# A change to a kernel

A Trainium2 kernel in Tile for eight cores. Each change is traced through the code before it is run; then its result is given, and at the end why.

## The inputs

From the reference program:

~~~python
D_MODEL = 1024
BATCH = 1
SEQ = 256
DEPTH = 2
GRID_W = 64
CTX_LEN = 256
F_GROUPS = 4
F_DIM = 64
F_WIDTH = F_GROUPS * F_DIM
A_HEADS = 4
A_DH = 64
A_DV = 2 * A_DH
A_QK_WIDTH = A_HEADS * 2 * A_DH
A_WIDTH = A_HEADS * A_DV
Q_BLOCK = 128
ROPE_BASE = 10000.0
G_GROUPS = 4
G_DIM = 64
G_WIDTH = G_GROUPS * G_DIM
CHUNK = 128
MIX_WIDTH = F_WIDTH + A_WIDTH + G_WIDTH
IN_COLS = F_WIDTH + 2 * A_QK_WIDTH + A_WIDTH + 2 * G_WIDTH
COL_SPLITS = [F_WIDTH, F_WIDTH + A_QK_WIDTH, F_WIDTH + 2 * A_QK_WIDTH, F_WIDTH + 2 * A_QK_WIDTH + A_WIDTH]
N_EXPERTS = 16
N_EXPERT_GROUPS = 4
EXPERTS_PER_GROUP = N_EXPERTS // N_EXPERT_GROUPS
TOP_K = 2
D_EXPERT = 512
LN_EPS = 1e-5
RMS_EPS = 1e-5
DEEPNORM_ALPHA = (2 * DEPTH) ** 0.25
DEEPNORM_BETA = (8 * DEPTH) ** -0.25
kernel_name = "hybrid_fourier_diffattn_sgu_moe_dit"
_drawn_inputs = setup_float32
def setup_float32(seed: int = 0) -> dict:
    key = jax.random.key(0)
    ks = jax.random.split(key, 22)
    D = D_MODEL
    f32 = jnp.float32
    def nrm(k, shape, scale):
        return jax.random.normal(k, shape, f32) * scale
    return {
        "x": nrm(ks[0], (BATCH, SEQ, D), 1.0),
        "c": nrm(ks[1], (BATCH, D), 1.0),
        "ctx": nrm(ks[2], (BATCH, CTX_LEN, D), 1.0),
        "c_ctx": nrm(ks[3], (D,), 1.0),
        "w_ada": nrm(ks[4], (DEPTH, D, 6 * D), 0.5 * D ** -0.5),
        "b_ada": nrm(ks[5], (DEPTH, 6 * D), 0.02),
        "w_in": nrm(ks[6], (DEPTH, D, IN_COLS), D ** -0.5),
        "w_fourier": nrm(ks[7], (DEPTH, F_GROUPS, F_DIM, F_DIM), F_DIM ** -0.5),
        "diff_lambda": nrm(ks[8], (DEPTH, 4, A_DH), 0.1),
        "diff_subln": 1.0 + nrm(ks[9], (DEPTH, A_DV), 0.02),
        "sgu_ln_g": 1.0 + nrm(ks[10], (DEPTH, G_WIDTH), 0.02),
        "sgu_ln_b": nrm(ks[11], (DEPTH, G_WIDTH), 0.02),
        "sgu_w": nrm(ks[12], (DEPTH, G_GROUPS, CHUNK, CHUNK), CHUNK ** -0.5),
        "sgu_b": 1.0 + nrm(ks[13], (DEPTH, G_GROUPS, CHUNK), 0.02),
        "w_out": nrm(ks[14], (DEPTH, MIX_WIDTH, D), DEEPNORM_BETA * MIX_WIDTH ** -0.5),
        "ln_g": 1.0 + nrm(ks[15], (DEPTH, 2, D), 0.02),
        "ln_b": nrm(ks[16], (DEPTH, 2, D), 0.02),
        "w_router": nrm(ks[17], (D, N_EXPERTS), D ** -0.5),
        "router_bias": nrm(ks[18], (N_EXPERTS,), 0.01),
        "moe_w1": nrm(ks[19], (DEPTH, N_EXPERTS, D, D_EXPERT), D ** -0.5),
        "moe_w3": nrm(ks[20], (DEPTH, N_EXPERTS, D, D_EXPERT), D ** -0.5),
        "moe_w2": nrm(ks[21], (DEPTH, N_EXPERTS, D_EXPERT, D), DEEPNORM_BETA * D_EXPERT ** -0.5),
    }
def setup_float32(seed=0):
    import zlib
    import numpy as np
    out = dict(_drawn_inputs(seed))
    spreads = {}
    factors = {'b_ada': 2.833,
     'diff_lambda': 8.0,
     'diff_subln': 25.701,
     'sgu_ln_g': 44.147,
     'sgu_ln_b': 36.405,
     'sgu_b': 38.259}
    for name, (base, spread) in spreads.items():
        noise = np.random.default_rng([zlib.crc32(name.encode()), seed]).standard_normal(out[name].shape)
        drawn = base * np.exp(spread * noise) if base else spread * noise
        out[name] = jnp.asarray(drawn.astype(out[name].dtype))
    for name, factor in factors.items():
        out[name] = (out[name] * factor).astype(out[name].dtype)
    return out
def setup_inputs():
    return {k: jnp.asarray(v).astype(jnp.bfloat16) for k, v in setup_float32(0).items()}
~~~

## The kernel

This version passes the check below. Parts that the changes do not touch are left out, as marked.

~~~python
import math
import numpy as np
import ml_dtypes
from concourse import mybir
import concourse.bass as bass
F32 = mybir.dt.float32
BF = mybir.dt.bfloat16
A = mybir.AluOpType
AF = mybir.ActivationFunctionType
X = mybir.AxisListType.X
GROUPS = [list(range(8))]
ALPHA = 4.0 ** 0.25
LN_EPS = 1e-5
RMS_EPS = 1e-5
SHARD = ("core_a", "core_b", "hbm")
def input_shard_spec():
    return {
        "w_ada": (None, SHARD, None),
        "c": (None, SHARD),
        "c_ctx": (SHARD,),
        "moe_w1": (None, SHARD, None, None),
        "moe_w3": (None, SHARD, None, None),
        "moe_w2": (None, SHARD, None, None),
    }
def _consts():
# ... lines 26 to 37 left out
    one = np.ones((128, 128), np.float32)
# ... lines 39 to 47 left out
    dft = d4.transpose(3, 2, 0, 1, 4).reshape(2, 128, 512).astype(bf)
    inv = 10000.0 ** (-np.arange(0, 32, 2, dtype=np.float64) / 32)
    row = np.repeat(np.arange(4), 64)
    col = np.tile(np.arange(64), 4)
# ... lines 52 to 60 left out
    tab = np.zeros((2, 128, 768), np.float32)
# ... lines 62 to 68 left out
        same = (p[:, None] // T) == (p[None, :] // T)
# ... lines 70 to 73 left out
def kernel(tc, ins, outs):
    nc = tc.nc
    V, S, G, P = nc.vector, nc.scalar, nc.gpsimd, nc.tensor
# ... lines 77 to 80 left out
    tab_d = nc.inline_tensor(tab_np, name="ctab")
    pid = nc.partition_id()
    hh = pid // 2
    ss = pid % 2
    from contextlib import ExitStack
    es = ExitStack()
    cp = es.enter_context(tc.sbuf_pool(name="const", bufs=1))
    wp = es.enter_context(tc.sbuf_pool(name="wts", bufs=1))
    ap = es.enter_context(tc.sbuf_pool(name="act", bufs=1))
    pp = es.enter_context(tc.psum_pool(name="ps", bufs=4))
    sp = es.enter_context(tc.psum_pool(name="pss", bufs=1))
    tp = es.enter_context(tc.psum_pool(name="pst", bufs=2))
    def dma(out, in_, gate=None, q=None):
        d = (q or nc.sync).dma_start(out=out, in_=in_)
        if gate is not None:
            tc.add_manual_dep(d.ins, gate.ins.name,
                              mybir.DependencyInfo(mybir.DependencyClass.Sync, mybir.DependencyReason.DATA),
                              reason="bulk load behind an exchange")
        return d
    def sdma(out, in_):
        return dma(out, in_, q=nc.scalar)
    def mm(out, lhsT, rhs, start, stop):
        return P.matmul(out, lhsT, rhs, start=start, stop=stop)
    def interleaved(items):
        o, w, r = items[0][:3]
        first = mm(o, w, r, True, False)
        with tc.issue_after(first.ins):
            for i, it in enumerate(items[1:]):
                mm(it[0], it[1], it[2], False, i == len(items) - 2)
    def bank(dt=F32):
        return pp.tile([128, 512], F32, name="bank")
    S.preload_act_table_set("natural_log_exp_and_others")
    epsc = cp.tile([128, 1], F32, name="epsc")
    V.memset(epsc[:], LN_EPS)
    pk = cp.tile([128, 768], BF, name="pk")
    brow = cp.tile([96, 128], BF, name="brow")
    rows = cp.tile([66, 128], BF, name="rows")
    c2 = cp.tile([128, 2], BF, name="c2")
    def ada_load(l, parts, gate=None, t=None):
        t = t or wp.tile([128, 48, 128], BF, name="wada")
        for a, b in parts:
            dma(t[:, a:b].rearrange("p a f -> p (a f)"), ins["w_ada"][l, :, a * 128:b * 128], gate)
        return t
    wada0 = ada_load(0, [(0, 16)])
# ... lines 125 to 129 left out
    xr = ap.tile([128, 4, 1024], BF, name="xr", tag="b8", bufs=4)
    dma(xr[:, 0:2, :], ins["x"][0].rearrange("(c p) d -> p c d", p=128))
    def win_load(l):
        t = wp.tile([128, 8, 832], BF, name="win")
        w = ins["w_in"][l].rearrange("(a p) f -> p a f", p=128)
        def keys(gate=None):
            dma(t[:, :, 192:320], w[:, :, bass.ds(768 + hh * 128, 128)], gate)
        def rest(gate=None):
            dma(t[:, :, 64:192], w[:, :, bass.ds(256 + hh * 128, 128)], gate)
            dma(t[:, :, 448:704], w[:, :, 2048:2304], gate)
            dma(t[:, :, 704:832], w[:, :, bass.ds(1792 + ss * 128, 128)], gate)
            dma(t[:, :, 320:448], w[:, :, bass.ds(1280 + hh * 128, 128)], gate)
            dma(t[:, :, 0:64], w[:, :, bass.ds(hh * 64, 64)], gate)
        return t, keys, rest
    win0, win0_keys, win0_rest = win_load(0)
    tab = cp.tile([128, 768], F32, name="tab")
    cs = tab[:, 0:512].rearrange("p (k t) -> p k t", k=2)
    csq = tab[:, 512:768].rearrange("p (k t) -> p k t", k=2)
    def late_dma(out, in_):
        return dma(out, in_, gate_ms[0])
    xor_ = cp.tile([64, 1024], BF, name="xor_")
    def wout_load(l, gate):
        w = ins["w_out"][l]
        ta = wp.tile([128, 4, 1024], BF, name="woa")
        dma(ta[:], w[256:768, :].rearrange("(a p) f -> p a f", p=128), gate)
        ts = wp.tile([128, 2, 1024], BF, name="wos")
        dma(ts[:], w[768:1024, :].rearrange("(a p) f -> p a f", p=128), gate)
        tf = wp.tile([64, 4, 1024], BF, name="wof")
        dma(tf[:], w[0:256, :].rearrange("(a p) f -> p a f", p=64), gate)
        return ta, ts, tf
    def w1_load(l, e, gate):
        t = wp.tile([128, 8, 512], BF, name=f"w1_{e}")
        dma(t[:], ins["moe_w1"][l, e].rearrange("(a p) f -> p a f", p=128), gate)
        return t
    def w3_load(l, e, gate):
        t = wp.tile([128, 8, 512], BF, name=f"w3_{e}")
        dma(t[:], ins["moe_w3"][l, e].rearrange("(a p) f -> p a f", p=128), gate)
        return t
    def w2_load(l, e, gate):
        t = wp.tile([128, 4, 1024], BF, name=f"w2_{e}")
        dma(t[:], ins["moe_w2"][l, e].rearrange("(a p) f -> p a f", p=128), gate)
        return t
    def rsqrt(out, in_, eps):
        S.activation(out, in_, AF.Ln, bias=eps)
        S.activation(out, out, AF.Exp, scale=-0.5)
    cth = cp.tile([128, 2], F32, name="cth")
# ... lines 176 to 178 left out
    cact = cp.tile([128, 2], BF, name="cact")
    V.tensor_tensor(cact[:], cth[:], c2[:], A.mult)
    badaT = cp.tile([128, 96], F32, name="badaT")
    bada = badaT[:].rearrange("p (l m a) -> p l m a", l=2, m=6)
    prm = cp.tile([128, 66], F32, name="prm")
    lng = prm[:, 0:32].rearrange("p (l k a) -> p l k a", l=2, k=2)
    lnb = prm[:, 32:64].rearrange("p (l k a) -> p l k a", l=2, k=2)
    subl = cp.tile([128, 2], F32, name="subl")
    xown = ap.tile([128, 8, 64], F32, name="xown", tag="xown")
    def params():
        tps = tp.tile([128, 1024], BF, name="tps")
        P.transpose(tps[:, 0:66], rows[0:66, :], ident[0:66, 0:66])
        V.tensor_copy(prm[:], tps[:, 0:66])
        for l in range(2):
            li = 0.8 - 0.6 * math.exp(-0.3 * l)
            V.tensor_scalar(subl[:, l:l + 1], prm[:, 64 + l:65 + l], 1.0 - li, None, A.mult)
    def own_tokens():
        tps = tp.tile([128, 1024], BF, name="tps")
        for dt in range(8):
            P.transpose(tps[:, dt * 64:(dt + 1) * 64], xor_[:, dt * 128:(dt + 1) * 128], ident[0:64, 0:64])
        S.copy(xown[:].rearrange("p a t -> p (a t)"), tps[:, 0:512])
    gate_ms = [None]
    def mods_mm(l, wada, m0, m1):
        ps = bank()
        n = 8 * (m1 - m0)
        for i in range(n):
            mm(ps[:, i * 2:i * 2 + 2], wada[:, m0 * 8 + i, :], cact[:], True, True)
        ms = ap.tile([128, 96], F32, name="ms", bufs=2)
        gate_ms[0] = V.tensor_copy(ms[:, 0:2 * n], ps[:, 0:2 * n])
        return ms
    def mods_ag(ms, m0, m1):
        n = 16 * (m1 - m0)
        mr = ap.tile([128, 8, n], F32, name=f"mr{n}", **{32: dict(tag="u", bufs=2), 64: dict(tag="hf"), 96: dict(tag="xown")}[n])
        with tc.collective(replica_groups=GROUPS, shared_outs=[mr[:]], sems=1) as c:
            inc = c.remote_dma_broadcast_einops(mr[:], ms[:, 0:n], remote_sem=c.sems[0], repeat="R p f -> S p R f")
            c.wait_inc(c.sems[0], inc, acquire=[mr[:]])
        return mr
    mdt = [ap.tile([128, 6, 8, 2], F32, name=f"md{l}") for l in range(2)]
    def mods_sum(l, mr, m0, m1):
        md = mdt[l][:, m0:m1]
        V.tensor_reduce(md.rearrange("p m a s -> p (m a s)"), mr[:].rearrange("p r f -> p f r"), X, A.add)
        return V.tensor_tensor(md, md, bada[:, l, m0:m1].unsqueeze(3).to_broadcast([128, m1 - m0, 8, 2]), A.add)
    wsr = cp.tile([128, 2, 2, 128], BF, name="wsr")
    bsb = cp.tile([128, 2, 128], BF, name="bsb")
    gln = cp.tile([128, 2, 2, 128], BF, name="gln")
    wf = cp.tile([64, 2, 64], BF, name="wf")
    dft = cp.tile([128, 2, 2, 128], BF, name="dft")
    dlr = cp.tile([128, 2, 4, 64], BF, name="dlr")
    wrb = cp.tile([128, 8, 16], BF, name="wrb")
    rbb = cp.tile([128, 16], BF, name="rbb")
    disp = cp.tile([128, 6, 128], BF, name="disp")
    def late_loads():
        late_dma(xr[:, 2:4, :], ins["ctx"][0].rearrange("(c p) d -> p c d", p=128))
        win0_keys(gate_ms[0])
        win0_rest(gate_ms[0])
        late_dma(tab[:], tab_d[bass.ds(ss, 1), :, :].rearrange("o p f -> (o p) f"))
        late_dma(dlr[:].rearrange("p l k d -> p (l k d)"),
             ins["diff_lambda"][:, :, :].rearrange("l k d -> (l k d)").unsqueeze(0).to_broadcast([128, 512]))
        for l in range(2):
            late_dma(wsr[:, l], ins["sgu_w"][l, bass.ds(ss * 2, 2), :, :].rearrange("g q p -> q g p"))
        late_dma(gln[:, :, 0, :], ins["sgu_ln_g"][:, bass.ds(ss * 128, 128)].unsqueeze(0).to_broadcast([128, 2, 128]))
        late_dma(gln[:, :, 1, :], ins["sgu_ln_b"][:, bass.ds(ss * 128, 128)].unsqueeze(0).to_broadcast([128, 2, 128]))
        for gg in range(2):
            late_dma(bsb[gg * 64:(gg + 1) * 64, :, :],
                 ins["sgu_b"][:, bass.ds(ss * 2 + gg, 1), :].rearrange("l o q -> o l q").to_broadcast([64, 2, 128]))
        late_dma(wf[:], ins["w_fourier"][:, bass.ds(hh, 1), :, :].rearrange("l o c d -> (o c) l d"))
        late_dma(dft[:].rearrange("p k t n -> p (k t n)"), dft_d[bass.ds(ss, 1), :, :].rearrange("o p f -> (o p) f"))
        late_dma(wrb[:], ins["w_router"][:, :].rearrange("(a p) e -> p a e", p=128))
        late_dma(rbb[:], ins["router_bias"][:].unsqueeze(0).to_broadcast([128, 16]))
        late_dma(disp[:].rearrange("p a b -> p (a b)"), disp_d[:, :])
        late_dma(rows[0:32, :], ins["ln_g"][:, :, :].rearrange("l k (a p) -> (l k a) p", p=128))
        late_dma(rows[32:64, :], ins["ln_b"][:, :, :].rearrange("l k (a p) -> (l k a) p", p=128))
        late_dma(rows[64:66, :], ins["diff_subln"][:, :])
        ada_load(0, [(16, 48)], gate_ms[0], wada0)
        for st, nm_ in enumerate(("x", "ctx")):
            for c in range(2):
                late_dma(xor_[st * 32 + c * 16:st * 32 + (c + 1) * 16, :],
                         ins[nm_][0, bass.ds(pid * 16 + c * 128, 16), :])
    ms0 = mods_mm(0, wada0, 0, 2)
    late_loads()
    tps = tp.tile([128, 1024], BF, name="tps")
    P.transpose(tps[:, 0:96], brow[:], ident[0:96, 0:96])
    V.tensor_copy(badaT[:], tps[:, 0:96])
    mr0 = mods_ag(ms0, 0, 2)
    mods_sum(0, mr0, 0, 2)
    md0, md1 = mdt
    def derive(l, md):
        s1 = ap.tile([128, 8, 2], F32, name=f"s1_{l}")
        V.tensor_scalar(s1[:], md[:, 1], 1.0, None, A.add)
        s2 = ap.tile([128, 8, 2], F32, name=f"s2_{l}")
        V.tensor_scalar(s2[:], md[:, 4], 1.0, None, A.add)
        a2 = ap.tile([128, 8, 2], F32, name=f"a2_{l}")
        V.tensor_tensor(a2[:], s2[:], lng[:, l, 0, :].unsqueeze(2).to_broadcast([128, 8, 2]), A.mult)
        b2 = ap.tile([128, 8, 2], F32, name=f"b2_{l}")
        V.tensor_tensor(b2[:], s2[:], lnb[:, l, 0, :].unsqueeze(2).to_broadcast([128, 8, 2]), A.mult)
        V.tensor_tensor(b2[:], b2[:], md[:, 3], A.add)
        return s1, a2, b2
    s1_0 = ap.tile([128, 8, 2], F32, name="s1x")
    gate_m = V.tensor_scalar(s1_0[:], md0[:, 1], 1.0, None, A.add)
    wout0 = wout_load(0, gate_m)
    sh0 = md0[:, 0]
    hT = ap.tile([128, 8, 512], BF, name="hT", tag="b8", bufs=4)
    for st in range(2):
        for dp in range(2):
            tps = tp.tile([128, 1024], BF, name="tps")
            for d in range(4):
                for c in range(2):
                    P.transpose(tps[:, d * 256 + c * 128:d * 256 + (c + 1) * 128],
                                xr[:, st * 2 + c, (dp * 4 + d) * 128:(dp * 4 + d + 1) * 128], ident)
            for d in range(4):
                dt = dp * 4 + d
                o = hT[:, dt, st * 256:(st + 1) * 256]
                i = tps[:, d * 256:(d + 1) * 256]
                if d % 2:
                    S.activation(o, i, AF.Identity, bias=sh0[:, dt, st:st + 1], scale=s1_0[:, dt, st:st + 1])
                else:
                    V.tensor_scalar(o, i, s1_0[:, dt, st:st + 1], sh0[:, dt, st:st + 1], A.mult, A.add)
    nlam = cp.tile([128, 2], F32, name="nlam")
    ccw = cp.tile([64, 2, 128], BF, name="ccw")
    wsT = cp.tile([128, 2, 2, 128], BF, name="wsT")
    wrf = cp.tile([128, 8, 16], F32, name="wrf")
    rbf = cp.tile([128, 16], F32, name="rbf")
    def late_prep():
        dl2 = cp.tile([128, 2, 2, 64], F32, name="dl2")
# ... lines 303 to 305 left out
        dls = cp.tile([128, 4], F32, name="dls")
# ... lines 307 to 314 left out
    def prep_l(l):
        ps = bank()
        for k in range(2):
            mm(ps[0:64, k * 64:(k + 1) * 64], cc[0:64, k * 64:(k + 1) * 64], wf[:, l, :], True, True)
        S.copy(ccw[:, l, :], ps[0:64, 0:128])
        tps = tp.tile([128, 1024], BF, name="tps")
        for gg in range(2):
            P.transpose(tps[:, gg * 128:(gg + 1) * 128], wsr[:, l, gg, :], ident)
        S.copy(wsT[:, l].rearrange("p g q -> p (g q)"), tps[:, 0:256])
    def a2a(dst, src):
        with tc.collective(replica_groups=GROUPS, shared_outs=[dst], sems=1) as c:
            inc = c.remote_dma_broadcast_einops(dst, src, remote_sem=c.sems[0],
                                                rearrange="R p S f -> S p R f")
            c.wait_inc(c.sems[0], inc, acquire=[dst])
    def warm(rhs, n):
        wps = sp.tile([128, 512], F32, name="sps", bufs=2)
        for _ in range(n):
            mm(wps[:, 0:rhs.shape[-1]], ident, rhs, True, True)
    mid = {}
    def stage_a(l, win, hv, qsel, gsel, ns):
        fa = 16 * ns
        snd_a = ap.tile([128, 8, fa], BF, name=f"snda{l}", tag="snda")
        snd_s = ap.tile([128, 8, 16 + fa], BF, name=f"snds{l}", tag="snds")
        G.memset(snd_s[64:128, :, 16:16 + fa], 0.0)
        nq = 128 * ns
        with tc.manual_schedule(engines={mybir.EngineType.PE}):
            kps = bank()
            for dt in range(8):
                mm(kps[:], win[:, dt, 192:320], hv(dt, 0, 4), dt == 0, dt == 7)
            kT = ap.tile([128, 512], BF, name="kT")
            S.copy(kT[:], kps[:])
            qps = bank()
            for dt in range(8):
                mm(qps[:, 0:nq], win[:, dt, 64:192], qsel(dt), dt == 0, dt == 7)
            qT = ap.tile([128, 256], BF, name="qT")
            S.activation(qT[:, 0:nq], qps[:, 0:nq], AF.Copy, scale=0.125)
            rps = sp.tile([128, 512], F32, name="sps", bufs=2)
            rpq = sp.tile([128, 512], F32, name="sps", bufs=2)
# ... lines 353 to 359 left out
            t1 = ap.tile([128, 384], F32, name="rt1", tag="th", bufs=2)
            t2 = ap.tile([128, 384], F32, name="rt2", tag="th", bufs=2)
# ... lines 362 to 370 left out
            vb = ap.tile([128, 4, 128], BF, name="vb")
            for st in range(ns):
                nk = 512 if st == 0 else 256
                k0 = 0 if st == 0 else 256
                eb = ap.tile([128, 2, 512], BF, name=f"e{st}", tag=f"at{st}")
                ls = ap.tile([128, 2], F32, name=f"ls{st}")
                es = []
                for c in range(2):
                    sps = sp.tile([128, 512], F32, name="sps", bufs=2)
                    mm(sps[:, 0:nk], qT[c * 64:(c + 1) * 64, st * 128:(st + 1) * 128],
                       kT[c * 64:(c + 1) * 64, k0:k0 + nk], True, True)
                    nm = ap.tile([128, 1], F32, name=f"nm{st}{c}")
                    red = V.tensor_reduce(nm[:], sps[:, 0:nk], X, A.max, negate=True)
                    e = eb[:, c, :]
                    eact = S.activation(e[:, 0:nk], sps[:, 0:nk], AF.Exp, bias=nm[:], accum_out=ls[:, c:c + 1])
                    es.append(e)
                pieces.append((nk, k0, ls, es))
                if st == 0:
                    vps = bank()
                    if l == 0:
                        for ci in range(4):
                            for dt in range(8):
                                mm(vps[:, ci * 128:(ci + 1) * 128], hv(dt, ci, 1), win[:, dt, 320:448],
                                   dt == 0, dt == 7)
                        S.copy(vb[:].rearrange("p a b -> p (a b)"), vps[:])
                        with tc.issue_after(red.ins), tc.issue_after(eact.ins):
                            late_prep()
                    else:
                        for dt in range(8):
                            mm(vps[:], win[:, dt, 320:448], hv(dt, 0, 4), dt == 0, dt == 7)
                        vT = ap.tile([128, 512], BF, name="vT")
                        S.copy(vT[:], vps[:])
            for dt in range(8):
                mm(fps[0:64, 0:nf], win[:, dt, 0:64], hv(dt, 0, 2 * ns), dt == 0, dt == 7)
            if l == 0:
                with tc.issue_after(red.ins), tc.issue_after(eact.ins):
                    prep_l(0)
                    params()
            else:
                tps = tp.tile([128, 1024], BF, name="tps")
# ... lines 411 to 413 left out
            g2 = ap.tile([128, 384], F32, name="g2", tag="hf")
# ... lines 415 to 422 left out
            fT = ap.tile([64, 512], BF, name="fT")
            S.copy(fT[:, 0:nf], fps[0:64, 0:nf])
            aTs = []
            zps = zb = None
            for st, (nk, k0, ls, es) in enumerate(pieces):
                V.reciprocal(ls[:], ls[:])
                V.tensor_tensor(ls[:, 1:2], ls[:, 1:2], nlam[:, l:l + 1], A.mult)
                dg = ap.tile([128, 2, 128], BF, name=f"dg{st}", tag="sdg", bufs=2)
# ... lines 431 to 437 left out
                aT = ap.tile([128, 4, 128], BF, name=f"aT{st}", tag=["u", "g3"][st], bufs=2)
                if st == 0:
                    S.copy(aT[:, 0:2, :].rearrange("p a b -> p (a b)"), aps[:, 0:256])
                    V.tensor_copy(aT[:, 2:4, :].rearrange("p a b -> p (a b)"), aps[:, 256:512])
                    zps = bank()
                    for ci in range(2 * ns):
                        mm(zps[:, ci * 128:(ci + 1) * 128], fT[:, ci * 128:(ci + 1) * 128], ccw[:, l, :], True, True)
                    zb = ap.tile([128, 4, 128], BF, name="zb")
                    S.copy(zb[:, 0:2 * ns, :].rearrange("p a b -> p (a b)"), zps[:, 0:nf])
                else:
                    V.tensor_copy(aT[:, 0:2, :].rearrange("p a b -> p (a b)"), aps[:, 0:256])
                aTs.append((aT, nk // 128, k0 // 128))
            ops = bank()
            for st, (aT, n, o0) in enumerate(aTs):
                for kt in range(n):
                    mm(ops[:, st * 128:(st + 1) * 128], vb[:, o0 + kt, :], aT[:, kt, :], kt == 0, kt == n - 1)
            sq = ap.tile([128, 256], BF, name="osq")
            S.activation(sq[:, 0:nq], ops[:, 0:nq], AF.Square)
            yps = bank()
            for st in range(ns):
                for i in range(4):
                    tt, k = i // 2, i % 2
                    mm(yps[0:64, st * 128:(st + 1) * 128], zb[:, st * 2 + tt, k * 64:(k + 1) * 64],
                       dft[:, k, tt, :], i == 0, i == 3)
            bst = ap.tile([128, 6], F32, name="bst")
            V.bn_stats(bst[:], g2[:, 0:256])
            mv = ap.tile([128, 2], F32, name="mv")
            V.bn_aggr(mv[:], bst[:])
            rsqrt(mv[:, 1:2], mv[:, 1:2], epsc[:, 0:1])
            vn = ap.tile([128, 128], F32, name="vn")
            V.tensor_scalar(vn[:], g2[:, bass.ds(ss * 128, 128)], mv[:, 0:1], mv[:, 1:2], A.subtract, A.mult)
            V.tensor_tensor(vn[:], vn[:], gln[:, l, 0, :], A.mult)
            vnb = ap.tile([128, 128], BF, name="vnb")
            V.tensor_tensor(vnb[:], vn[:], gln[:, l, 1, :], A.add)
            mps = sp.tile([128, 512], F32, name="sps", bufs=2)
            mm(mps[:, 0:nq], on128, sq[:, 0:nq], True, True)
            rst = ap.tile([128, 256], F32, name="orst")
            rsqrt(rst[:, 0:nq], mps[:, 0:nq], epsc[:, 0:1])
            if l == 0:
                own_tokens()
                mid["ms0b"] = mods_mm(0, wada0, 2, 6)
            warm(aTs[0][0][:].rearrange("p a b -> p (a b)"), 6)
            xps = sp.tile([128, 512], F32, name="sps", bufs=2)
            for gg in range(2):
                mm(xps[gg * 64:(gg + 1) * 64, 0:128], vnb[:, gg * 64:(gg + 1) * 64], wsT[:, l, gg, :], True, True)
            for st in range(ns):
                V.scalar_tensor_tensor(snd_a[:, :, st * 16:(st + 1) * 16],
                                       ops[:, st * 128:(st + 1) * 128].rearrange("p (r j) -> p r j", j=16),
                                       subl[:, l:l + 1],
                                       rst[:, st * 128:(st + 1) * 128].rearrange("p (r j) -> p r j", j=16),
                                       A.mult, A.mult)
            S.copy(snd_s[0:64, :, 16:16 + fa].rearrange("p r (s j) -> p s r j", s=ns),
                   yps[0:64, 0:nq].rearrange("p (s r j) -> p s r j", s=ns, j=16))
            mx = ap.tile([128, 128], F32, name="mx")
            V.tensor_tensor(mx[:], xps[:, 0:128], bsb[:, l, :], A.add)
            V.tensor_tensor(snd_s[:, :, 0:16], g2[:, 256:384].rearrange("p (r j) -> p r j", j=16),
                            mx[:].rearrange("p (r j) -> p r j", j=16), A.mult)
        rcv_a = ap.tile([128, 8, fa], BF, name=f"rcva{l}", tag="rcva")
        a2a(rcv_a[:], snd_a[:])
        rcv_s = ap.tile([128, 8, 16 + fa], BF, name=f"rcvs{l}", tag="rcvs")
        a2a(rcv_s[:], snd_s[:])
        if l == 0:
            mid["gate"] = mods_sum(0, mods_ag(mid["ms0b"], 2, 6), 2, 6)
        return rcv_s, rcv_a
    def bcm(t, T):
        return t.unsqueeze(1).to_broadcast([128, 8, T])
    def bct(t, T):
        return t.unsqueeze(2).to_broadcast([128, 8, T])
    def layernorm(z, T, ns, a, b, out, out_v=None, hook=None):
        zz = ap.tile([128, 8, 2, T], BF, name="zz", tag="zz")
        for hf in range(2):
            hs = slice(hf * 4, hf * 4 + 4)
            S.activation(zz[:, hs, 1, :], z[:, hs], AF.Square)
            G.tensor_copy(zz[:, hs, 0, :], z[:, hs])
# ... lines 512 to 514 left out
        if hook is not None:
            with tc.issue_after(sm.ins):
                hook()
        sq = ap.tile([128, T], F32, name="lsq", tag="lsq")
# ... lines 519 to 526 left out
        tmp = ap.tile([128, 8, T], F32, name="tmpv", tag="tmpv")
# ... lines 528 to 531 left out
    def carry(z, rstd, x, l, k, T):
        tg = ap.tile([128, 8, T], F32, name="tmpg", tag="tmpg")
        G.tensor_tensor(tg[:], z[:, :, 0:T], bcm(rstd[:, 0:T], T), A.mult)
        G.tensor_tensor(tg[:], tg[:], bct(lng[:, l, k, :], T), A.mult)
        G.tensor_tensor(x[:], tg[:], bct(lnb[:, l, k, :], T), A.add)
    res_gate = [None]
    def resid(mmps, g, xo, T, ns, nm):
        n = T // ns
        z = ap.tile([128, 8, T], F32, name="z", tag="zt")
        for hf in range(2):
            hs = slice(hf * 4, hf * 4 + 4)
            zh = z[:, hs].rearrange("p a (s t) -> p a s t", s=ns)
            res_gate[0] = V.tensor_tensor(zh, mmps[:, hs].rearrange("p a (s t) -> p a s t", s=ns),
                                          g[:, hs, 0:ns].unsqueeze(3).to_broadcast([128, 4, ns, n]), A.mult)
            V.scalar_tensor_tensor(z[:, hs].rearrange("p a t -> p (a t)"), xo[:, hs].rearrange("p a t -> p (a t)"),
                                   ALPHA, z[:, hs].rearrange("p a t -> p (a t)"), A.mult, A.add)
        return z
    def stage_b(l, rcv, wout, xo, md, a2, b2, ns, after_mix, hook=None):
        woa, wos, wof = wout
        T = 32 * ns
        fa = 16 * ns
        ps = bank()
        o = ps[:, 0:8 * T].rearrange("p (a t) -> p a t", a=8)
        rcv_s, rcv_a = rcv
        after_mix()
        items = []
        for m in range(8):
            mc = slice(m * 128, (m + 1) * 128)
            for h in range(4):
                items.append((o[:, m, :], woa[:, h, mc],
                              rcv_a[:, 2 * h:2 * h + 2, :].rearrange("p c (s j) -> p s c j", j=16)))
        for m in range(8):
            mc = slice(m * 128, (m + 1) * 128)
            for g in range(4):
                items.append((o[:, m, :], wof[:, g, mc],
                              rcv_s[0:64, 2 * g:2 * g + 2, 16:16 + fa].rearrange("p c (s j) -> p s c j", j=16)))
            for q in range(2):
                items.append((o[:, m, :], wos[:, q, mc], rcv_s[:, q:2 * (2 * ns):2, 0:16]))
        interleaved(items)
        z = resid(o, md[:, 2], xo, T, ns, "b")
        hf = ap.tile([128, 8, T], F32, name="hf", tag="hf")
        rstd = layernorm(z, T, ns, a2, b2, hf[:].rearrange("p a (s t) -> p a s t", s=ns), hook=hook)
        nb = 128 // T
        per = 8 // nb
        W = per * 128
        hb = ap.tile([128, 8, T], BF, name=f"hb{l}", tag="hb")
        S.copy(hb[:, 0:4], hf[:, 0:4])
        S.copy(hb[:, 4:8], hf[:, 4:8])
        tps = tp.tile([128, 1024], BF, name="tps")
        for dt in range(8):
# ... lines 582 to 584 left out
        lps = bank()
        with tc.issue_after(lt.ins):
            for dt in range(8):
                for b in range(nb):
                    mm(lps[b * T:(b + 1) * T, 0:16], hf[:, dt, :], wrf[:, dt, :], dt == 0, dt == 7)
        hts = ap.tile([128, W], BF, name=f"hts{l}", tag="hts")
        S.copy(hts[:], tps[:, 0:W])
        htok = ap.tile([128, 8, W], BF, name=f"htok{l}", tag="b8", bufs=4)
        with tc.collective(replica_groups=GROUPS, shared_outs=[htok[:]], sems=1) as c:
            inc = c.remote_dma_broadcast_einops(htok[:], hts[:], remote_sem=c.sems[0], repeat="R p f -> S p R f")
            c.wait_inc(c.sems[0], inc, acquire=[htok[:]])
        x1 = ap.tile([128, 8, T], F32, name=f"x1_{l}", tag="x1_")
        def fin_x1():
            carry(z, rstd, x1, l, 0, T)
        sc = ap.tile([128, 16], F32, name="sc")
        sca = S.activation(sc[:], lps[:, 0:16], AF.Exp, scale=-1.0)
        ysn = ap.tile([128, 2, 8, 4 * T], BF, name=f"ysn{l}", tag="b8", bufs=4)
        with tc.issue_after(sca.ins):
            S.activation(ysn[:].rearrange("p a b c -> p (a b c)").rearrange("p (n k) -> p n k", k=128),
                         ident.unsqueeze(1).to_broadcast([128, T // 2, 128]), AF.Copy, scale=0.0)
        V.tensor_scalar(sc[:], sc[:], 1.0, None, A.add)
        V.reciprocal(sc[:], sc[:])
        sel = ap.tile([128, 16], F32, name="sel")
# ... lines 608 to 610 left out
        pr = ap.tile([128, 4, 6], F32, name="pr")
# ... lines 612 to 614 left out
        gs = ap.tile([128, 4], F32, name="gs")
        gm = ap.tile([128, 1], F32, name="gm")
# ... lines 617 to 621 left out
        t8 = ap.tile([128, 8], F32, name="t8")
        V.max(t8[:], sel[:])
        mk = ap.tile([128, 16], BF, name="mk")
        V.tensor_scalar(mk[:], sel[:], t8[:, 1:2], None, A.is_ge)
        nmk = ap.tile([128, 16], F32, name="nmk")
# ... lines 627 to 630 left out
        lastp = mm(pps[:, 16:32], disp[:, ci + 1, :], mk[:], True, True)
        with tc.issue_after(lastp.ins):
            warm(hts[:], 9 if l == 0 else 14)
        gsel = ap.tile([128, 16], F32, name="gsel")
        gd = ap.tile([128, 1], F32, name="gd")
        V.scalar_tensor_tensor(gsel[:], sel[:], t8[:, 1:2], sc[:], A.is_ge, A.mult, accum_out=gd[:])
        V.reciprocal(gd[:], gd[:])
        gsd = ap.tile([128, 8, 6], F32, name=f"gsd{l}", tag="gsd")
# ... lines 639 to 644 left out
    def stage_c(l, htok, gr, wts, ns, fin_x1, ysn, ag=None, derive_=None):
        T = 32 * ns
        N = 8 * T
# ... lines 648 to 654 left out
        pos = ap.tile([128, 8, 2], F32, name="pos")
        V.tensor_tensor(pos[:], gr[:, 1:9, 2:4], pads[2][:, 7:15, :], A.add)
        cmx = ap.tile([128, 1], F32, name="cmx")
        cnt = ap.tile([128, 1], mybir.dt.int32, name="cnt")
# ... lines 659 to 661 left out
        ghl = ap.tile([128, 8, 2, 2], BF, name="ghl")
        V.tensor_copy(ghl[:, :, :, 0], gr[:, 1:9, 0:2])
        V.tensor_tensor(ghl[:, :, :, 1], gr[:, 1:9, 0:2], ghl[:, :, :, 0], A.subtract)
        def one_pass(C):
            tail = C > 128
            nch = 3 if tail else 2
            oh = ap.tile([128, 8, 2, C], BF, name="oh", tag="qz")
# ... lines 669 to 678 left out
            hs = ap.tile([128, 8, 2 * C], BF, name="hs", tag="hs")
# ... lines 680 to 689 left out
            at = ap.tile([128, 2, 4, C], BF, name="at", tag="at1")
            st_ = ap.tile([128, nch, N], BF, name="st_", tag="at0")
            gsl = ap.tile([128, nch], F32, name="gsl", tag="gsl")
            yt = ap.tile([128, nch, 1024], BF, name="yt", tag="zz")
# ... lines 694 to 696 left out
            def slots():
                gsp = sp.tile([128, 512], F32, name="sps", bufs=2)
# ... lines 699 to 702 left out
                for c in range(nch):
                    tps = tp.tile([128, 1024], BF, name="tps")
# ... lines 705 to 710 left out
            for e in range(2):
                w1, w3, w2 = wts[e]
                for hm in range(2):
# ... lines 714 to 720 left out
                    th = ap.tile([128, 2 * C], F32, name="th", tag="th", bufs=2)
# ... lines 722 to 752 left out
        posk = ap.tile([128, 8, 2], F32, name="posk")
        def spill():
            W = per * 128
            oh = ap.tile([128, 8, 2, 64], BF, name="ohs", tag="b8", bufs=4)
# ... lines 757 to 760 left out
            xs = ap.tile([128, 1024], BF, name="xs", tag="at1")
# ... lines 762 to 767 left out
            tps = tp.tile([128, 1024], BF, name="tps")
            for dt in range(8):
                P.transpose(tps[:, dt * 128:(dt + 1) * 128], xs[:, dt * 128:(dt + 1) * 128], ident)
            hs = ap.tile([128, 8, 128], BF, name="hss", tag="hs")
# ... lines 772 to 778 left out
            th = ap.tile([128, 512], F32, name="ths", tag="at0")
# ... lines 780 to 784 left out
            at = ap.tile([128, 512], BF, name="ats", tag="th", bufs=2)
            V.tensor_tensor(at[:], th[:], p3[:], A.mult)
            tps = tp.tile([128, 1024], BF, name="tps")
            for m in range(4):
                P.transpose(tps[:, m * 128:(m + 1) * 128], at[:, m * 128:(m + 1) * 128], ident)
            aT = ap.tile([128, 4, 128], BF, name="aTs", tag="th", bufs=2)
            V.tensor_copy(aT[:].rearrange("p a s -> p (a s)"), tps[:, 0:512])
            gsp = sp.tile([128, 512], F32, name="sps", bufs=2)
            tps = tp.tile([128, 1024], BF, name="tps")
# ... lines 794 to 797 left out
            gsl = ap.tile([128, 1], F32, name="gsls", tag="gsl")
            for e in range(2):
                V.tensor_reduce(gsl[half[e], :], gsp[half[e], 2 * e:2 * e + 2], X, A.add)
            st_ = ap.tile([128, N], BF, name="sts", tag="tmpv")
            V.tensor_copy(st_[:], tps[:, 0:N])
            yt = ap.tile([128, 1024], BF, name="yts", tag="zz")
# ... lines 804 to 810 left out
            for m in range(8):
                yp = bank()
                mm(yp[:, 0:N], yt[:, m * 128:(m + 1) * 128], st_[:], True, True)
                dst = ysn[:, m // 4].rearrange("p r (a t) -> p r a t", a=4)[:, :, m % 4, :]
                V.tensor_tensor(dst, yp[:, 0:N].rearrange("p (r t) -> p r t", t=T), dst, A.add)
            V.tensor_scalar(posk[:], posk[:], -64.0, None, A.add)
        with tc.If(n_slots > cap):
            V.tensor_scalar(posk[:], pos[:], float(-cap), None, A.add)
            with tc.For_i(0, (n_slots + (63 - cap)) // 64, 1):
                spill()
            V.tensor_scalar(pos[:], pos[:], 0.0, None, A.add)
        last = one_pass(cap)
        yrc = ap.tile([128, 2, 8, 4 * T], BF, name=f"yrc{l}", tag="b8", bufs=4)
        with tc.collective(replica_groups=GROUPS, shared_outs=[yrc[:]], sems=2) as c:
            incs = [c.remote_dma_broadcast_einops(yrc[:, hf], ysn[:, hf], remote_sem=c.sems[hf],
                                                  rearrange="R p S f -> S p R f") for hf in range(2)]
            for hf in range(2):
                c.wait_inc(c.sems[hf], incs[hf], acquire=[yrc[:, hf]])
        if derive_ is not None:
            with tc.issue_after(last.ins):
                derive_()
        ps = bank()
        for hf in range(2):
            for r in range(8):
                mm(ps[:, hf * 4 * T:(hf + 1) * 4 * T], ident, yrc[:, hf, r, :], r == 0, r == 7)
        return ps[:, 0:8 * T].rearrange("p (a t) -> p a t", a=8)
    grs = []
    for l in range(2):
        g = ap.tile([128, 9, 6], F32, name=f"gr{l}")
        G.memset(g[:], 0.0)
        grs.append(g)
    pads = []
    for i in range(3):
        g = ap.tile([128, 16, 2], F32, name=f"pad{i}")
        G.memset(g[:], 0.0)
        pads.append(g)
    qs = ap.tile([128, 8, 2, 128], BF, name="qs", tag="qz")
    hT5 = hT[:].rearrange("p a (s c t) -> p a s c t", s=2, c=2)
    for st in range(2):
        V.tensor_copy(qs[:, :, st, :], hT5[:, :, st, bass.ds(ss, 1), :].rearrange("p a o t -> p a (o t)"))
    gsx = ap.tile([128, 8, 128], BF, name="gsx", tag="zz")
    V.tensor_copy(gsx[:], hT[:, :, bass.ds(hh * 128, 128)])
    rcv = stage_a(0, win0, lambda dt, c0, n: hT[:, dt, c0 * 128:(c0 + n) * 128],
                  lambda dt: qs[:, dt, :, :].rearrange("p s t -> p (s t)"),
                  lambda dt: gsx[:, dt, :], 2)
    nxt = {}
    def after_mix0():
        g = mid["gate"]
        mid["wada1"] = ada_load(1, [(0, 24), (24, 48)], g)
        nxt["w"] = [[w1_load(0, 0, g), w3_load(0, 0, g)], [w1_load(0, 1, g)]]
        prep_l(1)
    def mid_mm():
        mid["ms"] = mods_mm(1, mid["wada1"], 0, 6)
    def mid_ag():
        mid["mr"] = mods_ag(mid["ms"], 0, 6)
    def mid_derive():
        mods_sum(1, mid["mr"], 0, 6)
        s1_1, a2_1, b2_1 = derive(1, md1)
        an = ap.tile([128, 8, 2], F32, name="an")
        bn = ap.tile([128, 8, 2], F32, name="bn")
        V.tensor_tensor(an[:], s1_1[:], lng[:, 0, 1, :].unsqueeze(2).to_broadcast([128, 8, 2]), A.mult)
        V.tensor_tensor(bn[:], s1_1[:], lnb[:, 0, 1, :].unsqueeze(2).to_broadcast([128, 8, 2]), A.mult)
        V.tensor_tensor(bn[:], bn[:], md1[:, 0], A.add)
        mid.update(a2=a2_1, b2=b2_1, an=an, bn=bn)
    _, a2_0, b2_0 = derive(0, md0)
    htok, x1, grc, fin_x1, ysn = stage_b(0, rcv, wout0, xown, md0, a2_0, b2_0, 2, after_mix0, mid_mm)
    gg0 = cp.tile([128, 1], F32, name="gg0")
    gate_g = V.tensor_copy(gg0[:], grc[:, 1, 0:1])
    nxt["w"][1].append(w3_load(0, 1, gate_g))
    moe0 = [nxt["w"][e] + [w2_load(0, e, gate_g)] for e in range(2)]
    win1, kk, rr = win_load(1)
    kk(gate_g)
    rr(gate_g)
    wout1 = wout_load(1, gate_g)
    moe1 = [[w1_load(1, e, gate_g), w3_load(1, e, gate_g)] for e in range(2)]
    ys = stage_c(0, htok, grc, moe0, 2, fin_x1, ysn, mid_ag, mid_derive)
    a2_1, b2_1, an, bn = [mid[k] for k in ("a2", "b2", "an", "bn")]
    z = resid(ys, md0[:, 5], x1, 64, 2, "c")
    hb = ap.tile([128, 8, 64], BF, name="hbn", tag="hb")
    rstd = layernorm(z, 64, 2, an, bn, hb[:].rearrange("p a (s t) -> p a s t", s=2))
    warm(hb[:].rearrange("p a t -> p (a t)"), 6)
    hag = ap.tile([128, 8, 512], BF, name="hag", tag="b8", bufs=4)
    with tc.collective(replica_groups=GROUPS, shared_outs=[hag[:]], sems=1) as c:
        inc = c.remote_dma_broadcast_einops(hag[:], hb[:].rearrange("p a t -> p (a t)"),
                                            remote_sem=c.sems[0], repeat="R p f -> S p R f")
        c.wait_inc(c.sems[0], inc, acquire=[hag[:]])
    x2 = ap.tile([128, 8, 32], F32, name="x2")
    hag5 = hag[:].rearrange("p r (a s j) -> p s a r j", a=8, s=4)
    qs1 = ap.tile([128, 8, 8, 16], BF, name="qs1", tag="qz")
    gs1 = ap.tile([128, 8, 8, 16], BF, name="gs1", tag="zz")
    c1 = hh % 2
    hag4 = hag[:].rearrange("p r (a s) -> p r a s", a=8)
    hag_a = hag[:].rearrange("p r (a s) -> p a r s", a=8)
    g1 = V.tensor_copy(qs1[:], hag_a[:, :, :, bass.ds(ss * 16, 16)])
    for e in range(2):
        moe1[e].append(w2_load(1, e, g1))
    carry(z, rstd, x2, 0, 1, 32)
    V.tensor_copy(gs1[:], hag_a[:, :, :, bass.ds(c1 * 16, 16)])
    def hv1(dt, c0, n):
        if n == 1:
            return hag5[:, c0, dt, :, :]
        return hag5[:, c0:c0 + n, dt, :, :]
    rcv = stage_a(1, win1, hv1, lambda dt: qs1[:, dt, :, :].rearrange("p r j -> p (r j)"),
                  lambda dt: gs1[:, dt, :, :].rearrange("p r j -> p (r j)"), 1)
    htok, x1, grc, fin_x1, ysn = stage_b(1, rcv, wout1, x2, md1, a2_1, b2_1, 1, lambda: None)
    ys = stage_c(1, htok, grc, moe1, 1, fin_x1, ysn)
    z = resid(ys, md1[:, 5], x1, 32, 1, "d")
    xo = ap.tile([128, 2, 32, 4], BF, name="xo")
# ... lines 919 to 921 left out
    fo = ap.tile([128, 256], BF, name="fo")
    tps = tp.tile([128, 1024], BF, name="tps")
# ... lines 924 to 926 left out
    fin = ap.tile([128, 8, 256], BF, name="fin", tag="b8", bufs=4)
    with tc.collective(replica_groups=GROUPS, shared_outs=[fin[:]], sems=1) as c:
        inc = c.remote_dma_broadcast_einops(fin[:], fo[:], remote_sem=c.sems[0], repeat="R p f -> S p R f")
        c.wait_inc(c.sems[0], inc, acquire=[fin[:]])
    ov = outs[0][0].rearrange("(c r j) (q f) -> c (j q) r f", c=2, r=8, q=4)
    for k in range(2):
# ... lines 933 to 935 left out
~~~

## The check

Each version is built for the chip and then run in the instruction-level simulator with its race detector on. The run must end, and the outputs must be finite and agree with the reference within bounds. A version can fail by a data race, a semaphore race, a deadlock, NaN or inf, wrong values, a read of memory that it has not written, or a refusal by the build. The simulator fills memory that was never written with NaN and refuses most reads of bytes that still belong to an earlier tile. Tile gives a tile its slot at its first write; tiles of one tag take their slots in the order in which the code first writes them, while other ready work may be reordered; a deadlock over slots is found when the kernel is built.

## Change 1, to the kernel above

~~~diff
--- before.py
+++ after.py
@@ -154,8 +154,8 @@
         dma(ta[:], w[256:768, :].rearrange("(a p) f -> p a f", p=128), gate)
         ts = wp.tile([128, 2, 1024], BF, name="wos")
         dma(ts[:], w[768:1024, :].rearrange("(a p) f -> p a f", p=128), gate)
-        tf = wp.tile([64, 4, 1024], BF, name="wof")
-        dma(tf[:], w[0:256, :].rearrange("(a p) f -> p a f", p=64), gate)
+        tf = wp.tile([128, 2, 1024], BF, name="wof")
+        dma(tf[:], w[0:256, :].rearrange("(a p) f -> p a f", p=128), gate)
         return ta, ts, tf
     def w1_load(l, e, gate):
         t = wp.tile([128, 8, 512], BF, name=f"w1_{e}")
@@ -208,7 +208,7 @@
         return ms
     def mods_ag(ms, m0, m1):
         n = 16 * (m1 - m0)
-        mr = ap.tile([128, 8, n], F32, name=f"mr{n}", **{32: dict(tag="u", bufs=2), 64: dict(tag="hf"), 96: dict(tag="xown")}[n])
+        mr = ap.tile([128, 8, n], F32, name=f"mr{n}", **{32: dict(tag="u", bufs=2), 96: dict(tag="xown")}[n])
         with tc.collective(replica_groups=GROUPS, shared_outs=[mr[:]], sems=1) as c:
             inc = c.remote_dma_broadcast_einops(mr[:], ms[:, 0:n], remote_sem=c.sems[0], repeat="R p f -> S p R f")
             c.wait_inc(c.sems[0], inc, acquire=[mr[:]])
@@ -230,8 +230,8 @@
     def late_loads():
         late_dma(xr[:, 2:4, :], ins["ctx"][0].rearrange("(c p) d -> p c d", p=128))
         win0_keys(gate_ms[0])
+        late_dma(tab[:], tab_d[bass.ds(ss, 1), :, :].rearrange("o p f -> (o p) f"))
         win0_rest(gate_ms[0])
-        late_dma(tab[:], tab_d[bass.ds(ss, 1), :, :].rearrange("o p f -> (o p) f"))
         late_dma(dlr[:].rearrange("p l k d -> p (l k d)"),
              ins["diff_lambda"][:, :, :].rearrange("l k d -> (l k d)").unsqueeze(0).to_broadcast([128, 512]))
         for l in range(2):
@@ -335,7 +335,6 @@
         fa = 16 * ns
         snd_a = ap.tile([128, 8, fa], BF, name=f"snda{l}", tag="snda")
         snd_s = ap.tile([128, 8, 16 + fa], BF, name=f"snds{l}", tag="snds")
-        G.memset(snd_s[64:128, :, 16:16 + fa], 0.0)
         nq = 128 * ns
         with tc.manual_schedule(engines={mybir.EngineType.PE}):
             kps = bank()
@@ -457,8 +456,9 @@
             for st in range(ns):
                 for i in range(4):
                     tt, k = i // 2, i % 2
-                    mm(yps[0:64, st * 128:(st + 1) * 128], zb[:, st * 2 + tt, k * 64:(k + 1) * 64],
-                       dft[:, k, tt, :], i == 0, i == 3)
+                    for ph in (slice(0, 64), slice(64, 128)):
+                        mm(yps[ph, st * 128:(st + 1) * 128], zb[:, st * 2 + tt, k * 64:(k + 1) * 64],
+                           dft[:, k, tt, :], i == 0, i == 3)
             bst = ap.tile([128, 6], F32, name="bst")
             V.bn_stats(bst[:], g2[:, 0:256])
             mv = ap.tile([128, 2], F32, name="mv")
@@ -486,18 +486,32 @@
                                        subl[:, l:l + 1],
                                        rst[:, st * 128:(st + 1) * 128].rearrange("p (r j) -> p r j", j=16),
                                        A.mult, A.mult)
-            S.copy(snd_s[0:64, :, 16:16 + fa].rearrange("p r (s j) -> p s r j", s=ns),
-                   yps[0:64, 0:nq].rearrange("p (s r j) -> p s r j", s=ns, j=16))
+            S.copy(snd_s[:, :, 16:16 + fa].rearrange("p r (s j) -> p s r j", s=ns),
+                   yps[:, 0:nq].rearrange("p (s r j) -> p s r j", s=ns, j=16))
             mx = ap.tile([128, 128], F32, name="mx")
             V.tensor_tensor(mx[:], xps[:, 0:128], bsb[:, l, :], A.add)
             V.tensor_tensor(snd_s[:, :, 0:16], g2[:, 256:384].rearrange("p (r j) -> p r j", j=16),
                             mx[:].rearrange("p (r j) -> p r j", j=16), A.mult)
         rcv_a = ap.tile([128, 8, fa], BF, name=f"rcva{l}", tag="rcva")
-        a2a(rcv_a[:], snd_a[:])
         rcv_s = ap.tile([128, 8, 16 + fa], BF, name=f"rcvs{l}", tag="rcvs")
-        a2a(rcv_s[:], snd_s[:])
+        dst = [rcv_a[:], rcv_s[:]]
         if l == 0:
-            mid["gate"] = mods_sum(0, mods_ag(mid["ms0b"], 2, 6), 2, 6)
+            mrb = ap.tile([128, 8, 64], F32, name="mr64", tag="hf")
+            dst.append(mrb[:])
+        with tc.collective(replica_groups=GROUPS, shared_outs=dst, sems=len(dst)) as c:
+            incs = [c.remote_dma_broadcast_einops(rcv_a[:], snd_a[:], remote_sem=c.sems[0],
+                                                  rearrange="R p S f -> S p R f")]
+            if l == 0:
+                ib = c.remote_dma_broadcast_einops(mrb[:], mid["ms0b"][:, 0:64], remote_sem=c.sems[2],
+                                                   repeat="R p f -> S p R f")
+            incs.append(c.remote_dma_broadcast_einops(rcv_s[:], snd_s[:], remote_sem=c.sems[1],
+                                                      rearrange="R p S f -> S p R f"))
+            if l == 0:
+                incs.append(ib)
+            for i, t in enumerate(dst):
+                c.wait_inc(c.sems[i], incs[i], acquire=[t])
+        if l == 0:
+            mid["gate"] = mods_sum(0, mrb, 2, 6)
         return rcv_s, rcv_a
     def bcm(t, T):
         return t.unsqueeze(1).to_broadcast([128, 8, T])
@@ -560,11 +574,15 @@
             for h in range(4):
                 items.append((o[:, m, :], woa[:, h, mc],
                               rcv_a[:, 2 * h:2 * h + 2, :].rearrange("p c (s j) -> p s c j", j=16)))
+        for i in range(16):
+            for par in range(2):
+                m = (i // 2 + par) % 8
+                g = i % 2 * 2 + par
+                ph = slice(par * 64, par * 64 + 64)
+                items.append((o[:, m, :], wof[ph, g // 2, m * 128:(m + 1) * 128],
+                              rcv_s[ph, 2 * g:2 * g + 2, 16:16 + fa].rearrange("p c (s j) -> p s c j", j=16)))
         for m in range(8):
             mc = slice(m * 128, (m + 1) * 128)
-            for g in range(4):
-                items.append((o[:, m, :], wof[:, g, mc],
-                              rcv_s[0:64, 2 * g:2 * g + 2, 16:16 + fa].rearrange("p c (s j) -> p s c j", j=16)))
             for q in range(2):
                 items.append((o[:, m, :], wos[:, q, mc], rcv_s[:, q:2 * (2 * ns):2, 0:16]))
         interleaved(items)
@@ -857,7 +875,7 @@
     def after_mix0():
         g = mid["gate"]
         mid["wada1"] = ada_load(1, [(0, 24), (24, 48)], g)
-        nxt["w"] = [[w1_load(0, 0, g), w3_load(0, 0, g)], [w1_load(0, 1, g)]]
+        nxt["w"] = [[w1_load(0, 0, g), w3_load(0, 0, g)], []]
         prep_l(1)
     def mid_mm():
         mid["ms"] = mods_mm(1, mid["wada1"], 0, 6)
@@ -876,7 +894,7 @@
     htok, x1, grc, fin_x1, ysn = stage_b(0, rcv, wout0, xown, md0, a2_0, b2_0, 2, after_mix0, mid_mm)
     gg0 = cp.tile([128, 1], F32, name="gg0")
     gate_g = V.tensor_copy(gg0[:], grc[:, 1, 0:1])
-    nxt["w"][1].append(w3_load(0, 1, gate_g))
+    nxt["w"][1] += [w1_load(0, 1, gate_g), w3_load(0, 1, gate_g)]
     moe0 = [nxt["w"][e] + [w2_load(0, e, gate_g)] for e in range(2)]
     win1, kk, rr = win_load(1)
     kk(gate_g)
~~~

### Trace

1. Hunks in order.
- `wof` changes from [64,4,1024] to [128,2,1024], with its load.
- `mods_ag` drops key 64.
- The `tab` load moves ahead of `win0_rest`.
- The memset of `snd_s[64:128]` goes.
- `yps` is written in two partition halves.
- The `S.copy` into `snd_s` covers 128 partitions.
- Two or three exchanges share one collective with 2 or 3 semaphores; `mrb` is in tag "hf".
- The `wof` items in `stage_b` use both row halves.
- `w1_load(0, 1, ...)` moves from gate `g` to `gate_g`.

2. `wof` layout. The load places row a*128+p of `w[0:256]` at partition p, block a. Group g has rows 64g to 64g+63, so it sits in block g//2 at partitions (g%2)*64 onward. The use is `wof[ph, g // 2, ...]` with `g = i % 2 * 2 + par` and `ph` starting at par*64. For g=3, par is 1 and g//2 is 1: partitions 64 to 127, block 1, rows 192 to 255. That matches. Bytes per partition fall from 8192 to 4096.

3. Are all 32 pairs (m,g) hit once? With par=0, m=i//2 runs 0..7, each with g=0 and g=2. With par=1, m=(i//2+1)%8 runs 1..7,0, each with g=1 and g=3. The last trip, i=15, gives (7,2) and (0,3). Coverage is complete, and `interleaved` still sets start only on the first `woa` matmul, whose 128-partition output clears the bits of the whole bank, and stop on the last `wos` one.

4. Who writes the upper half of `rcv_s`? `for ph in (slice(0, 64), slice(64, 128))` writes `yps` in both halves with the same `zb` and `dft` operands. Then `S.copy(snd_s[:, :, 16:16 + fa]...` reads `yps[:, 0:nq]`, all 128 partitions. The first 16 columns are still written by the `V.tensor_tensor`. So every byte of `snd_s` has a writer, and in columns 16:16+fa partitions 64..127 hold a duplicate of 0..63, which is what the odd groups need. The removed memset leaves no gap.

5. `yps` accumulation. For st=0 the order is i=0 lower, i=0 upper, then i=1 lower and so on. Each half's start clears only its own two quadrants, since the Trainium skill's PSUM page makes the zero region a bank times the quadrants written. The st=1 starts come after the st=0 groups have received i=3. Concurrent column tiles on disjoint partitions of one bank are allowed by the same page; the sums are right.

6. Collective. For l=0, `dst` is [rcv_a, rcv_s, mrb]; `incs` ends as [a, s, ib]. The sends name sems 0, 2, 1 for a, ib, s. The waits pair sems[0] with a, sems[1] with s and sems[2] with ib. Each semaphore gets one kind of increment. For l=1 there are two of each. No wait can be met by another send's increments.

7. Could tag "hf" form a cycle? `g2` holds the slot, and its last read is `V.tensor_tensor(snd_s[:, :, 0:16], g2[:, 256:384]...`, written before the collective and needing nothing from it. `mrb` takes the slot next, and `mods_sum(0, mrb, 2, 6)` reads it before `hf` of `stage_b` is written. The source `mid["ms0b"]` has its first 2*32=64 columns filled by `mods_mm(0, wada0, 2, 6)`. Readiness of `mrb` at peers is covered because it is in `shared_outs=dst`. The slot order stays g2, mrb, hf, so no cycle appears.

8. Remaining key uses of `mods_ag`: (0,2) gives 32 and (0,6) gives 96; both are in the dict. `mid["gate"]` is still set from `mods_sum` before `after_mix0` reads it.

9. Weights. `nxt["w"][1]` starts as an empty list, then `+=` adds w1 and w3, and `w2_load` follows, so `w1, w3, w2 = wts[e]` unpacks correctly. The layer-1 tile `w1_1` is written later in the code. `tab` is only reordered on the queue; its gate is unchanged.

10. Row tiles in `stage_b`. The items with par=0 have lhsT and rhs on partitions 0..63, and those with par=1 on 64..127, so K=64 in two disjoint row groups. All outputs are `o[:, m, :]`, a view of one `bank()`: 8*64 fp32 = 2048 bytes at T=64, exactly one bank, all four quadrants. First trip: (m0, rows 0-63), then (m1, rows 64-127). Middle: i=1 par=1 writes m=1 from rows 64-127, and i=2 par=0 then writes m=1 from rows 0-63, the very same columns. Last: m=7 then m=0.

11. Does anything hold the second back? The first matmul's `issue_after` orders issue only. The queue gives TensorE issue order, but the TensorE page has matmuls on different row groups run concurrently, starting about 4 ns apart. The PSUM page says different row tiles may not access one bank at the same time, that software must keep them apart, and that such writes raise the collision at 4 or more columns; each matmul here has 64 or 32. The m rotation changes columns, and columns do not matter: the conflict is per bank and quadrant. Tile orders these two TensorE writes by queue only, and no semaphore lies between them.

12. Is the pattern already closed in the rest? In `stage_a` the scores with `qT[c * 64:(c + 1) * 64]` go to a fresh `sps` tile per c, hence separate banks. The old `wof` items all used rows 0..63, one row tile, and the 128-row items overlap both halves. So the alternating halves in one bank are new with this change.

13. Weighing. Layout, coverage, semaphores, slots and written bytes all hold. The one fault found is the pair of row tiles writing one PSUM bank with no order beyond the queue, met in layer 0's `stage_b` on every core. The forecast is a PSUM bank conflict, reported as a race; the remaining doubt is whether the detector treats the two row tiles as concurrent.

Verdict before the run: it fails with a data race (chance of passing: 33 in 100).

### Result

The version failed with a data race.

~~~text
concourse.bass_interp.WorkerRaceCondition: Worker process crashed during simulation: 1 (exit code 1), 2 (exit code 1), 3 (exit code 1), 5 (exit code 1), 8 (exit code 1)
Worker 1 raised bass_rust.PsumBankConflict: PSUM bank conflict (core 0): PE WRITE(bank_616) and the earlier PE WRITE(bank_616) both use PSUM bank 1, partitions 0-31, and nothing orders them: the earlier instruction is PE instruction #512 and engine PE is only synchronized with PE instructions through #438. PSUM collision: two Tensor Engine matmuls from different row tiles (stationary operands at SBUF partitions 0 and 64, tiling mode 64x128) write the same PSUM bank quadrant (partitions 0-127 and 0-127) without ordering. The PE array runs different row tiles of one tiling mode concurrently; on  [cut]
Prior Instruction I-664 :  PE Matmult wait:S[DMAHOSTGEN1_88]>=32 out=[dt.float32@bank_616_set:[[512, 128], [1, 64]]] in=[dt.bfloat16@rcvs0_595_set+16:[[384, 64], [16, 2], [48, 2], [1, 16]], dt.bfloat16@wof_222_set:[[2048, 64], [1, 128]]] start_tensor_calc=False stop_tensor_calc=False tile_size=(64, 128) tile_position=(0, 0) ldweights=False  layer=timed_kernel
Current Instruction I-665 :  PE Matmult out=[dt.float32@bank_616_set+64:[[512, 128], [1, 64]]] in=[dt.bfloat16@rcvs0_595_set+24688:[[384, 64], [16, 2], [48, 2], [1, 16]], dt.bfloat16@wof_222_set+131200:[[2048, 64], [1, 128]]] start_tensor_calc=False stop_tensor_calc=False tile_size=(64, 128) tile_position=(64, 0) ldweights=False  layer=timed_kernel
Prior Instruction Traceback:
File "kernel.py", line 894, in kernel
htok, x1, grc, fin_x1, ysn = stage_b(0, rcv, wout0, xown, md0, a2_0, b2_0, 2, after_mix0, mid_mm)
File "kernel.py", line 588, in stage_b
interleaved(items)
File "kernel.py", line 109, in interleaved
mm(it[0], it[1], it[2], False, i == le
~~~

## Trying a fix

Steps 10 and 11 found this fault. I-664 (`wof` at partition 0) and I-665 (`wof` at partition 64) both write `bank_616`, with PE synchronized only through #438. A repair must remove the differing row tiles in both layers while still using both halves; 128-row products do so.

~~~diff
--- before.py
+++ after.py
@@ -575,11 +575,14 @@
                 items.append((o[:, m, :], woa[:, h, mc],
                               rcv_a[:, 2 * h:2 * h + 2, :].rearrange("p c (s j) -> p s c j", j=16)))
-        for i in range(16):
-            for par in range(2):
-                m = (i // 2 + par) % 8
-                g = i % 2 * 2 + par
-                ph = slice(par * 64, par * 64 + 64)
-                items.append((o[:, m, :], wof[ph, g // 2, m * 128:(m + 1) * 128],
-                              rcv_s[ph, 2 * g:2 * g + 2, 16:16 + fa].rearrange("p c (s j) -> p s c j", j=16)))
+        fr = ap.tile([128, 2, 2, fa], BF, name=f"fr{l}", tag="fr")
+        for par in range(2):
+            ph = slice(par * 64, par * 64 + 64)
+            for a in range(2):
+                g = a * 2 + par
+                V.tensor_copy(fr[ph, a, :, :], rcv_s[ph, 2 * g:2 * g + 2, 16:16 + fa])
+        for m in range(8):
+            for a in range(2):
+                items.append((o[:, m, :], wof[:, a, m * 128:(m + 1) * 128],
+                              fr[:, a, :, :].rearrange("p c (s j) -> p s c j", j=16)))
         for m in range(8):
             mc = slice(m * 128, (m + 1) * 128)
~~~

Every product into the bank now contracts 128 rows, so no two row tiles differ. Block a pairs groups 2a and 2a+1 in both `wof` and `fr`, and 16 products cover the same sums. The new tile takes 256 bytes per partition, against 4096 saved in `wof`. The copies wait for `rcv_s` only, so no cycle is expected. The larger risk is a fault in the merged collective or layer 1 that the first stop hid. Chance of passing: 85 in 100.

The patched version passed the check.

The run confirms that 128-row products end the conflict and that values, slots and the merged collective pass; the patched version was not run on a chip. It cures the fault: no two row tiles meet in the bank. It gives up the paired 64-row products and adds four copies in each layer. "A repair must remove the differing row tiles" is too strict: giving each row tile its own bank and adding the two partial sums afterwards would also keep them apart, though that was not tried. "The copies wait for `rcv_s` only" is false: with tag "fr" and one slot, layer 1's copies also wait for layer 0's last reads of `fr`.

## Why change 1 failed

The rule is in the Trainium skill's PSUM page: different row tiles of one tiling mode may not write one bank quadrant at the same time, and software must keep them apart. Tile does not do that here: it gives two TensorE writes queue order only. Before the change every 64-row `wof` product used rows 0-63, one row tile, and the 128-row products span both halves. A chip would be harmed: the page reports error 1004 at 4 or more columns per matmul, and these have 64 (32 in layer 1). This kernel on a chip: not run.

The trace in hindsight. Steps 10 and 11 decided it, and both hold. The doubt in step 13, whether the detector treats the two row tiles as concurrent, is settled: it does. The patched version keeps the block layout of `wof`, the duplicated `yps` halves, the dropped memset, the merged collective, `mrb` in "hf", the dropped key 64 and the moved `w1_load`. It passed, so what steps 2 and 4 to 9 conclude about these parts held together in the simulator, though no run tested one of them alone. Step 7's slot order rested partly on left-out lines around `g2`.

To carry over. When a change makes matmuls use different row tiles of one tiling mode, check that they share no PSUM bank quadrant, or that a wait on the first one's completion or an explicit drain lies between them. Different columns of one bank, and queue order, do not separate them.
